# A change to a kernel

A Trainium2 kernel in raw Bass. Each change is traced through the code before it is run; then its result is given, and at the end why.

## The inputs

From the reference program:

~~~python
D_MODEL = 1024
BATCH = 1
SEQ = 128
DEPTH = 2
DEC_BATCH = 1
DEC_SEQ = 512
PAST_LEN = 128
GRID_W = 64
N_EVEN = (DEPTH + 1) // 2
N_ODD = DEPTH // 2
HEAD_DIM = 64
NA_WIDTH = D_MODEL // 2
NA_HEADS = NA_WIDTH // HEAD_DIM
WIN_ROWS = 8
WIN_COLS = 16
FN_WIDTH = D_MODEL // 2
FN_GROUP_DIM = 64
FN_GROUPS = FN_WIDTH // FN_GROUP_DIM
SG_WIDTH = D_MODEL
SG_GROUPS = 4
SG_GROUP_DIM = SG_WIDTH // SG_GROUPS
CHUNK = 128
N_EXPERTS = 16
N_EXPERT_GROUPS = 4
EXPERTS_PER_GROUP = N_EXPERTS // N_EXPERT_GROUPS
TOP_K = 2
EXPERT_FF = D_MODEL // 4
EPS = 1e-6
NEG_INF = -1e30
kernel_name = "hybrid_natten_fnet_gmlp_moe_diffusion_step"
_drawn_inputs = setup_inputs
def setup_inputs(seed: int = 0) -> dict:
    key = jax.random.key(seed)
    ks = jax.random.split(key, 32)
    def nrm(k, shape, scale):
        return jax.random.normal(k, shape, jnp.float32) * scale
    D = D_MODEL
    return {
        "x_prompt": nrm(ks[0], (BATCH, SEQ, D), 1.0),
        "x_sample": nrm(ks[1], (DEC_BATCH, DEC_SEQ, D), 1.0),
        "cache_k": nrm(ks[2], (DEC_BATCH, N_EVEN, PAST_LEN, NA_HEADS, HEAD_DIM), 1.0),
        "cache_v": nrm(ks[3], (DEC_BATCH, N_EVEN, PAST_LEN, NA_HEADS, HEAD_DIM), 1.0),
        "c": nrm(ks[4], (DEC_BATCH, D), 1.0),
        "c_ctx": nrm(ks[5], (D,), 1.0),
        "ada_w": nrm(ks[6], (DEPTH, D, 6 * D), 0.5 * D ** -0.5),
        "ada_b": nrm(ks[7], (DEPTH, 6 * D), 0.02),
        "norm1_g": 1.0 + nrm(ks[8], (DEPTH, D), 0.1),
        "norm2_g": 1.0 + nrm(ks[9], (DEPTH, D), 0.1),
        "na_w_in": nrm(ks[10], (N_EVEN, D, 3 * NA_WIDTH + FN_WIDTH), D ** -0.5),
        "na_w_out": nrm(ks[11], (N_EVEN, NA_WIDTH + FN_WIDTH, D), (NA_WIDTH + FN_WIDTH) ** -0.5),
        "q_gain": 1.0 + nrm(ks[12], (N_EVEN, HEAD_DIM), 0.1),
        "k_gain": 1.0 + nrm(ks[13], (N_EVEN, HEAD_DIM), 0.1),
        "rpb": nrm(ks[14], (N_EVEN, NA_HEADS, 2 * WIN_ROWS - 1, 2 * WIN_COLS - 1), 0.1),
        "sg_w_in": nrm(ks[15], (N_ODD, D, 2 * SG_WIDTH), D ** -0.5),
        "sg_w_out": nrm(ks[16], (N_ODD, SG_WIDTH, D), SG_WIDTH ** -0.5),
        "sg_v_gain": 1.0 + nrm(ks[17], (N_ODD, SG_WIDTH), 0.1),
        "sg_w_s": nrm(ks[18], (N_ODD, SG_GROUPS, CHUNK, CHUNK), CHUNK ** -0.5),
        "sg_b_s": 1.0 + nrm(ks[19], (N_ODD, SG_GROUPS, CHUNK), 0.1),
        "router_w": nrm(ks[20], (D, N_EXPERTS), D ** -0.5),
        "router_b": nrm(ks[21], (N_EXPERTS,), 0.01),
        "moe_w_gate": nrm(ks[22], (DEPTH, N_EXPERTS, D, EXPERT_FF), D ** -0.5),
        "moe_w_up": nrm(ks[23], (DEPTH, N_EXPERTS, D, EXPERT_FF), D ** -0.5),
        "moe_w_down": nrm(ks[24], (DEPTH, N_EXPERTS, EXPERT_FF, D), EXPERT_FF ** -0.5),
    }
def setup_inputs(seed=0):
    import zlib
    import numpy as np
    out = dict(_drawn_inputs(seed))
    spreads = {}
    factors = {'q_gain': 2.947, 'rpb': 7.827}
    for name, (base, spread) in spreads.items():
        noise = np.random.default_rng([zlib.crc32(name.encode()), seed]).standard_normal(out[name].shape)
        drawn = base * np.exp(spread * noise) if base else spread * noise
        out[name] = __import__('jax').numpy.asarray(drawn.astype(out[name].dtype))
    for name, factor in factors.items():
        out[name] = (out[name] * factor).astype(out[name].dtype)
    return out
~~~

## The kernel

This version passes the check below. Parts that the changes do not touch are left out, as marked.

~~~python
from contextlib import ExitStack
import numpy as np
import concourse.bass as bass
from concourse import mybir
F32 = mybir.dt.float32
I32 = mybir.dt.int32
ALU = mybir.AluOpType
ACT = mybir.ActivationFunctionType
AX = mybir.AxisListType.X
P = 128
D = 1024
DC = D // P
GRID_W, GRID_R = 64, 8
TT = 5
TOK = TT * P
HEADS, HD = 8, 64
E, FF = 16, 256
# ... lines 18 to 20 left out
QUARTERS = [4, 5, 4, 3, 3, 2, 3, 5, 3, 2, 2, 6, 3, 3, 2, 2]
RANK_AT = [1, 3, 4, 5, 10, 6, 2, 7, 11, 12, 0, 8, 9, 13, 14]
QUARTER_AT = [sum(QUARTERS[:i]) for i in range(E)]
NPASS = sum(QUARTERS) // 4
RANKED = E - 1
MAXOV = 12
NTILE = NPASS + MAXOV
WSLOTS = 5
PLACES = 192
# ... lines 30 to 152 left out
    banks, before, last, turn = {}, {}, {}, 0
# ... lines 154 to 164 left out
def build(nc, x_prompt, x_sample, cache_k, cache_v, c, c_ctx, ada_w, ada_b, norm1_g, norm2_g, na_w_in, na_w_out,
          q_gain, k_gain, rpb, sg_w_in, sg_w_out, sg_v_gain, sg_w_s, sg_b_s, router_w, router_b, moe_w_gate,
          moe_w_up, moe_w_down, dft, tables, mask, route_consts, y_prompt, y_sample, k_ctx, v_ctx):
    with ExitStack() as ctx:
        def sb(name, n):
            return ctx.enter_context(nc.sbuf_tensor(name, [P, n], F32))
        def sem(name):
            return ctx.enter_context(nc.semaphore(name))
# ... lines 173 to 175 left out
        UV_N = 10240
        UV, RING, BZ, PS, SM = sb("uv", UV_N), sb("ring", 9 * 2048), sb("bz", 6144), sb("ps", 2560), sb("small", 472)
        X = Xr[:, :].rearrange("p (t d) -> p t d", t=TT)
# ... lines 179 to 209 left out
        w12 = small(2 * TT).rearrange("p (s t) -> p s t", s=2)
        idx_i = small(NTILE).bitcast(I32)
# ... lines 212 to 248 left out
        ws = PS[:, 0:512].rearrange("p (g n) -> p g n", g=SG)
        wst = PS[:, 512:1024].rearrange("p (g n) -> p g n", g=SG)
        vgain = PS[:, 1024:2048]
# ... lines 252 to 254 left out
        g_b = BZ[:, 0:2048].rearrange("p (q n) -> p q n", q=2)
        sc_b = BZ[:, 2048:4096].rearrange("p (q n) -> p q n", q=2)
        sh_b = BZ[:, 4096:6144].rearrange("p (q n) -> p q n", q=2)
        tmp = [UV[:, 0:512], UV[:, 512:1024]]
        XG = UV[:, 0:3072].rearrange("p (b n) -> p b n", b=3)
# ... lines 260 to 265 stand in the diff
        assert 8416 + RC_N <= 9216
        rc_at = [0]
# ... lines 268 to 271 left out
        rank4, rank16, oi, iota, tile_lo = const(4), const(E), const(MAXOV), const(PLACES), const(NTILE)
        ranks, expert_no, first_row, room = const(RANKED), const(RANKED), const(RANKED), const(RANKED)
        rw2 = UV[:, 3200:3456].rearrange("p (q c e) -> p q c e", q=2, c=DC)
        shift_rows = UV[0:2, 3456:3472]
        shifts = UV[:, 3472:3504].rearrange("p (q e) -> p q e", q=2)
# ... lines 277 to 287 left out
        ids_i = UV[:, 9984:9984 + RANKED].bitcast(I32)
# ... lines 289 to 292 left out
        def late(n):
            ov_at[0] += n
            assert ov_at[0] <= 6144
# ... lines 296 to 302 stand in the diff
        le, ovx = late(MAXOV * E).rearrange("p (o e) -> p o e", o=MAXOV), late(1 + MAXOV)
        start, cap, excess, rank_key, rank_of, ids = late(E), late(E), late(E), late(RANKED), late(RANKED), late(RANKED)
        rank_oh, by_rank = [late(RANKED * RANKED).rearrange("p (a b) -> p a b", a=RANKED) for _ in range(2)]
        tok_low, tok_high = late(RANKED), late(RANKED)
        bank = [ctx.enter_context(nc.psum_tensor(f"bank{i}", [P, 512], F32)) for i in range(8)]
# ... lines 308 to 314 stand in the diff
        h2_rows = [dram(f"h2_rows{l}", (TOK, D)) for l in range(2)]
        y_rows = dram("y_rows", (NTILE * P, D))
# ... lines 317 to 329 left out
        x_mid, x_out = sem("x_mid"), sem("x_out")
# ... lines 331 to 337 left out
        bcast_in, bcast_g_in = sem("bcast_in"), sem("bcast_g_in")
# ... lines 339 to 345 left out
        late_onehot, late_idx_mm, late_idx_ready = sem("late_onehot"), sem("late_idx_mm"), sem("late_idx_ready")
# ... lines 347 to 349 left out
        def expert_steps(eng, body):
            for e in range(NPASS):
                body(e, e % 3, e // 3, (e - 1) // 3)
        def rounds(s):
            return len(range(s, NPASS, 3))
        v_normed, ring_free = sem("v_normed"), sem("ring_free")
        expert_in = [sem(f"expert_in{s}") for s in range(WSLOTS)]
        gathered = [sem(f"gathered{s}") for s in range(3)]
# ... lines 358 to 371 stand in the diff
        for _, reader in JOBS:
            reads[reader] += 1
# ... lines 374 to 377 left out
        def jbank(key):
            return bank[JOB_BANK[key]]
        def job_free(pe, key):
            if SAME_BANK_BEFORE[key] is not None:
# ... lines 382 to 384 left out
        def mod(layer, q, kind):
            return mod_rows[layer][kind // 2][q:q + 1, D * (kind % 2):D * (kind % 2) + D]
        def wait_mod(eng, layer, g):
            eng.wait_ge(mod_out[layer][g], 32)
        def cnd(t):
            return 0 if t == 0 else 1
# ... lines 391 to 417 left out
        def _(sp):
# ... lines 419 to 474 left out
            def load_down(layer, e, s, arrived=None):
                sp.dma_start(down_at(s), moe_w_down[layer].rearrange("e (p c) n -> e p (c n)", c=2)[e])\
                    .then_inc(x_or_down_in[s] if arrived is None else arrived, 16)
            def ranked_expert(p):
                return sp.value_load(ids_i[0:1, p - 1:p], min_val=0, max_val=E - 1)
            for layer in range(2):
# ... lines 481 to 490 left out
                for q in range(2):
                    for dst, kind in ((g_b, 2), (sc_b, 4), (sh_b, 3)):
                        sp.dma_start(dst[:, q, :], mod(layer, q, kind).to_broadcast([P, D])).then_inc(bcast_in, 16)
# ... lines 494 to 501 left out
                for p in range(1, WSLOTS):
# ... lines 503 to 506 left out
                    if p == 4:
                        sp.wait_ge(late_idx_mm, layer + 1)
                    load_gate_up(layer, ex, p)
# ... lines 510 to 517 stand in the diff
                    come = [p for p in range(WSLOTS, E) if LAST_PASS[FOLLOWS[p]] == e]
                    ex = [ranked_expert(p) for p in come]
                    sp.wait_ge(gu_mm, NPASS * layer + e + 1)
                    for p, x in zip(come, ex):
                        load_gate_up(layer, x, SLOT[p])
                    sp.wait_ge(down_mm, NPASS * layer + e + 1)
                    for p, x in zip(come, ex):
                        load_down(layer, x, SLOT[p])
# ... lines 526 to 534 stand in the diff
                def load_overflow(o):
                    s = (o + 1) % 3
                    ex = sp.value_load(over_i[0:1, o + 1:o + 2], min_val=0, max_val=E - 1)
                    load_gate_up(layer, ex, s, o_[f"in{s}"])
                    load_down(layer, ex, s, o_[f"in{s}"])
                for e in range(FIRST_OVERFLOW, NPASS):
                    refill(e)
                    sp.wait_ge(down_mm, NPASS * layer + e + 1)
                    for o, p in enumerate(OVERFLOW_AFTER):
                        if LAST_PASS[p] == e:
                            with sp.If(n_over > o):
                                load_overflow(o)
                    store_y(e, e % 3)
                for s in range(3):
                    sp.wait_ge(y_stored[s], 16 * rounds(s) * (layer + 1))
                sp.sem_inc(o_["landed"], 16)
# ... lines 551 to 558 stand in the diff
                        sp.sem_inc(o_[f"stored{s}"], 1)
                    if o + 3 < MAXOV:
                        with sp.If(n_over > o + 3):
                            sp.wait_ge(o_["down_mm"], o + 1)
                            load_overflow(o + 3)
                if layer == 0:
                    sp.wait_ge(ring_free, 1)
                    for b in (2, 3, 1, 0):
                        if b == 2:
                            sp.wait_ge(got[0], 32)
                        if b == 3:
                            sp.wait_ge(got[TT - 1], 32)
# ... lines 571 to 574 left out
            for t in range(TT):
                sp.wait_ge(x_out, TT + t + 1)
                sp.dma_start(ydst(t), X[:, t, :]).then_inc(out_done, 16)
# ... lines 578 to 580 left out
        def _(pool):
# ... lines 582 to 598 left out
            nc.gpsimd.memset(UV[:, 0:768], 0.0).then_inc(rows_zeroed, 1)
            nc.gpsimd.memset(UV[:, 7680:9984], 0.0).then_inc(rows_zeroed, 1)
# ... lines 601 to 613 left out
            nc.gpsimd.tensor_tensor(rsq, msq, nhalf.to_broadcast([P, 80]), ALU.pow).then_inc(qk_rs, 1)
# ... lines 615 to 621 left out
            for layer in range(2):
                if layer == 1:
# ... lines 624 to 626 left out
                    nc.gpsimd.tensor_tensor(rsv, msv, nhalf.to_broadcast([P, 20]), ALU.pow).then_inc(v_rs, 1)
# ... lines 628 to 634 left out
                def gather(e, s, signal):
                    nc.gpsimd.indirect_dma_start(
                        out=XG[:, s, :], out_offset=None, in_=h2_rows[layer][:, :],
                        in_offset=bass.IndirectOffsetOnAxis(ap=idx_i[:, e:e + 1], axis=0)).then_inc(signal, 16)
                for e in range(NPASS):
                    if e == 1:
                        pool.wait_ge(idx_ready, 2 * layer + 2)
                    if e >= 3:
                        pool.wait_ge(xt_mm, NPASS * layer + e - 2)
                    gather(e, e % 3, gathered[e % 3])
                pool.wait_ge(routed, layer + 1)
                n_over = pool.value_load(over_i[0:1, 0:1], min_val=0, max_val=MAXOV)
                pool.wait_ge(xt_mm, NPASS * (layer + 1))
                pool.wait_ge(late_idx_ready, layer + 1)
# ... lines 649 to 655 left out
                pool.wait_ge(ov[layer]["landed"], n_over * 16 + 16)
                pool.sem_inc(rows_zeroed, 1)
                for t in range(TT):
                    for k in range(2):
                        nc.gpsimd.indirect_dma_start(
                            out=picked_rows(t)[:, k, :], out_offset=None, in_=y_rows[:, :],
                            in_offset=bass.IndirectOffsetOnAxis(ap=slot_i[:, t, k:k + 1], axis=0))\
                            .then_inc(got[t], 16)
        @blk.scalar
        def _(act):
            def square_sum(k):
# ... lines 667 to 669 left out
                nc.scalar.activation(junk, X[:, t, :], ACT.Square, accum_out=ss[:, t:t + 1]).then_inc(sumsq, 1)
            act.dma_start(ident, route_consts[:, RC_N:RC_N + P]).then_inc(x_or_down_in[0], 16)
            for t in range(TT):
                act.dma_start(X[:, t, :], xsrc(t)).then_inc(x_or_down_in[t], 16)
# ... lines 674 to 676 left out
            act.dma_start(kgain_b, k_gain[0:1, :].to_broadcast([P, HD])).then_inc(small_in, 16)
            act.dma_start(rb, router_b.rearrange("(o e) -> o e", o=1).to_broadcast([P, E])).then_inc(small_in, 16)
# ... lines 679 to 683 left out
            for t in range(TT + 1):
# ... lines 685 to 687 left out
                if t:
                    act.wait_ge(rstd, t)
                    nc.scalar.activation(H[:, t - 1, :], X[:, t - 1, :], ACT.Copy, scale=rs[:, t - 1:t]).then_inc(normed, 1)
            def read_tile(layer, key, t):
                act.wait_ge(mod1_set, 2 * (layer + 1))
                wait_job(act, key)
                for c in range(4):
                    ins = nc.scalar.activation(HT[:, c, P * t:P * (t + 1)], jbank(key)[:, P * c:P * (c + 1)],
                                               ACT.Identity, bias=mod1[:, layer, cnd(t), 0, c:c + 1],
                                               scale=mod1[:, layer, cnd(t), 1, c:c + 1])
                ins.then_inc(job_read_act, 1)
            def read_transposes():
                read_tile(0, ("tc", 0), 0)
                for c in range(1, DC, 2):
                    key = ("t", c)
                    wait_job(act, key)
                    nc.scalar.activation(latent_out(c), by_row(jbank(key)[:, :]), ACT.Identity,
                                         bias=mod1[:, 0, 1, 0, c:c + 1],
                                         scale=mod1[:, 0, 1, 1, c:c + 1]).then_inc(job_read_act, 1)
            def copy_job(key, out, in_=None):
                wait_job(act, key)
                nc.scalar.activation(out, jbank(key)[:, :] if in_ is None else in_, ACT.Copy).then_inc(job_read_act, 1)
            def out_and_route(layer):
# ... lines 711 to 716 left out
                for t in range(TT):
# ... lines 718 to 721 left out
                    act.wait_ge(x_mid, 2 * TT * layer + 2 * (t + 1))
                    square_sum((2 * layer + 1) * TT + t)
# ... lines 724 to 757 stand in the diff
                n_over = act.value_load(over_i[0:1, 0:1], min_val=0, max_val=MAXOV)
                def read_xt_over(n, s):
                    act.wait_ge(o_["xt_mm"], n)
                    nc.scalar.activation(XT[:, s, 0:4, :], bank[0][:, :].rearrange("p (c n) -> p c n", c=4),
                                         ACT.Copy).then_inc(o_["xt_act"], 1)
                with act.If(n_over > 0):
                    read_xt_over(1, 1)
                with act.Fori(0, MAXOV // 3) as g:
                    for u in range(3):
                        o, s = 3 * g + u, (u + 1) % 3
                        with act.If(n_over > o):
                            act.wait_ge(o_["gu_mm"], o + 1)
                            nc.scalar.activation(silu_g, bank[2][:, 0:FF], ACT.Silu).then_inc(o_["silu"], 1)
                            with act.If(n_over > o + 1):
                                read_xt_over(o + 2, (s + 1) % 3)
# ... lines 773 to 786 stand in the diff
                    n = TT * b + t
                    if n == 2:
# ... lines 789 to 795 left out
                    nc.scalar.activation(H[:, t, 512 * b:512 * b + 512], jbank(key)[:, :], ACT.Copy)\
# ... lines 797 to 816 left out
            for m in range(4):
# ... lines 818 to 822 left out
                nc.scalar.activation(out[:, HALF:512], sums[:, HALF - 2:0:-1], ACT.Copy).then_inc(job_read_act, 1)
# ... lines 824 to 833 left out
            nc.scalar.activation(KT[:, :, 0:P], jbank(key)[:, :].rearrange("p (g n) -> p g n", g=4), ACT.Copy,
                                 scale=gcol[:, 1:2]).then_inc(job_read_act, 1)
# ... lines 836 to 846 left out
            act.dma_start(y_rows[NPASS * P:, :].rearrange("(p o) (b n) -> p (o b) n", p=P, n=P),
                          zeros.unsqueeze(1).to_broadcast([P, MAXOV * DC, P])).then_inc(y_zeroed, 16)
# ... lines 849 to 861 left out
                    if v >= PAIR_LAG:
                        read_pt(2 * (v - PAIR_LAG) + par)
# ... lines 864 to 872 stand in the diff
                key = ("p", 1, b, t)
                dst = V1 if b >= 2 else U1
# ... lines 875 to 893 stand in the diff
            gelu(2, 2)
            read_tile(1, ("tt", 4, 0), 4)
# ... lines 896 to 899 left out
            act.dma_start(vgain, sg_v_gain[0:1, :].to_broadcast([P, D])).then_inc(sg_in, 16)
# ... lines 901 to 906 left out
            for t in range(TT):
                for h in range(2):
                    key = ("ut", t, h)
                    copy_job(key, HT[:, 4 * h:4 * h + 4, P * t:P * (t + 1)],
# ... lines 911 to 918 stand in the diff
            def link(ins):
                steps[0] += 1
                ins.then_inc(dve_step, 1)
                dve.wait_ge(dve_step, steps[0])
            link(nc.vector.memset(nhalf, -0.5))
            for b in (5, 6):
                nc.vector.memset(bank[b][:, :], 0.0).then_inc(banks_zeroed, 1)
            def mean_square(k):
                t = k % TT
                dve.wait_ge(sumsq, k + 1)
                nc.vector.tensor_scalar(ms[:, t:t + 1], ss[:, t:t + 1], 1.0 / D, EPS, ALU.mult, ALU.add)\
                    .then_inc(meansq, 1)
# ... lines 931 to 941 left out
            def set_mod1(layer):
                dve.wait_ge(modt_mm, 2 * layer + 1)
                for q in range(2):
                    nc.vector.tensor_copy(mod1[:, layer, q, :, :].rearrange("p k c -> p (k c)"),
                                          bank[7][:, :].rearrange("p (b r) -> p b r", r=32)[:, :, q]).then_inc(mod1_set, 1)
# ... lines 947 to 952 left out
            def read_tile(layer, key, t):
                dve.wait_ge(mod1_set, 2 * (layer + 1))
                wait_job(dve, key)
                for c in range(4):
                    ins = nc.vector.tensor_scalar(HT[:, 4 + c, P * t:P * (t + 1)], jbank(key)[:, P * c:P * (c + 1)],
                                                  mod1[:, layer, cnd(t), 1, 4 + c:5 + c],
                                                  mod1[:, layer, cnd(t), 0, 4 + c:5 + c], ALU.mult, ALU.add)
                ins.then_inc(job_read_dve, 1)
# ... lines 961 to 969 left out
            def bc(a, n):
                return a.unsqueeze(2).to_broadcast([P, a.shape[1], n])
            def row(a, n):
                return a.unsqueeze(1).to_broadcast([P, n, a.shape[1]])
            def tt(out, a, b, op):
                link(nc.vector.tensor_tensor(out, a, b, op))
            def set_mod2(layer):
                dve.wait_ge(modt_mm, 2 * layer + 2)
                nc.vector.tensor_copy(mod2[layer].rearrange("p k c q -> p (k c) q"),
                                      bank[7][:, :].rearrange("p (b r) -> p b r", r=32)[:, :, 0:2]).then_inc(mod2_set, 1)
            def out_and_route(layer):
                def add_half(t, b):
# ... lines 982 to 988 left out
                    nc.vector.tensor_tensor(X[:, t, cols], X[:, t, cols], tmp[b], ALU.add).then_inc(x_mid, 1)
                    dve.wait_ge(x_mid, 2 * TT * layer + 2 * t + b + 1)
                def logits(t):
                    dve.wait_ge(logits_done, TT * layer + t + 1)
                    nc.vector.scalar_tensor_tensor(lgs[t % 2], logit_sum[:, t, :], rs[:, t:t + 1],
                                                   shifts[:, cnd(t), :], ALU.mult, ALU.add).then_inc(logits_ready, 1)
# ... lines 995 to 1020 left out
                def place(t):
# ... lines 1022 to 1024 left out
                    nc.vector.tensor_tensor(place_oh[t % 2], bc(pos2, PLACES), row(iota, 2), ALU.is_equal).then_inc(placed, 1)
# ... lines 1026 to 1037 left out
                for t in range(TT):
# ... lines 1039 to 1061 left out
                    nc.vector.tensor_tensor(H[:, t, :], H[:, t, :], sh_b[:, cnd(t), :], ALU.add).then_inc(h2_ready, 1)
# ... lines 1063 to 1069 left out
                nc.vector.tensor_copy(idx_i[:, 0:1], idx_low[:, 0:1]).then_inc(idx_ready, 1)
# ... lines 1071 to 1083 left out
                nc.vector.tensor_copy(idx_i[:, 1:NPASS], idx_pass[:, 1:NPASS]).then_inc(idx_ready, 1)
# ... lines 1085 to 1108 left out
            def route_slots(layer):
# ... lines 1110 to 1114 left out
                tt(big, big, row(delta, TT), ALU.mult)
                tt(rowno, pos, row(start, TT), ALU.add)
                tt(rowno, rowno, big, ALU.add)
                for k in range(2):
                    tt(prod, picks[:, :, k, :], rowno, ALU.mult)
                    red(sl[:, TT * k:TT * (k + 1)], prod, ALU.add)
                nc.vector.tensor_copy(slot_i, sl.rearrange("p (s t) -> p t s", s=2)).then_inc(slots_set, 1)
                tt(late_tiles, bc(sl, NTILE), row(tile_lo, 2 * TT), ALU.is_ge)
                red(hi, late_tiles, ALU.add)
                link(nc.vector.tensor_scalar(hi, hi, -1.0, None, ALU.add))
# ... lines 1125 to 1134 stand in the diff
                    dve.wait_ge(xt_mm, n)
# ... lines 1136 to 1156 stand in the diff
                route_weights(layer)
# ... lines 1158 to 1164 stand in the diff
                    nc.vector.tensor_copy(XT[:, s, 4:8, :], bank[1][:, :].rearrange("p (c n) -> p c n", c=4))\
# ... lines 1166 to 1191 stand in the diff
                for t in range(TT):
                    n = TT * b + t
# ... lines 1194 to 1197 left out
                    if n == 8:
                        dve.wait_ge(z_in, 32)
                        dve.wait_ge(ada_mm, ADA_N)
                        for y in range(3):
                            ins = nc.vector.tensor_tensor(
# ... lines 1203 to 1220 left out
            nc.vector.tensor_tensor(kout.rearrange("p (h d) -> p h d", d=HD),
                                    H[:, 0, 512:1024].rearrange("p (h d) -> p h d", d=HD),
                                    kgain_b.unsqueeze(1).to_broadcast([P, HEADS, HD]), ALU.mult).then_inc(qk_normed, 1)
            def copy_job(key, out, in_=None):
                wait_job(dve, key)
                nc.vector.tensor_copy(out, jbank(key)[:, :] if in_ is None else in_).then_inc(job_read_dve, 1)
# ... lines 1227 to 1277 left out
            for u in range(len(UNITS)):
# ... lines 1279 to 1282 left out
                if u >= NCTX:
                    hp, qt, par = UNITS[u]
                    band = jbank(("s", u))[:, 0:BAND].rearrange("p (k r) -> p k r", r=GRID_R)
                    link(nc.vector.tensor_tensor(band, band, ZM[:, 2 * hp + par, BIAS_TYPE[qt - 1], :, :], ALU.add))
# ... lines 1287 to 1292 left out
            normalise(len(UNITS) - 1)
            read_o(3)
# ... lines 1295 to 1305 stand in the diff
            for t in range(TT):
                wait_read(dve, ("p", 1, 3, t))
                link(nc.vector.tensor_tensor(sqv, V1[:, t, :], V1[:, t, :], ALU.mult))
                link(nc.vector.tensor_reduce(ssv[:, SG * t:SG * t + SG], sqv.rearrange("p (g d) -> p g d", g=SG), AX,
                                             ALU.add))
            nc.vector.tensor_scalar(msv, ssv, SG / D, EPS, ALU.mult, ALU.add).then_inc(v_ms, 1)
            dve.wait_ge(v_rs, 1)
            for t in range(TT):
                r = rsv[:, SG * t:SG * t + SG].unsqueeze(2).to_broadcast([P, SG, D // SG])
# ... lines 1315 to 1317 left out
            for t in range(TT):
                for b in range(2):
# ... lines 1320 to 1322 left out
                    for i in range(2):
                        g = 2 * b + i
                        u_ = U1[:, t, 256 * g:256 * g + 256]
                        ins = nc.vector.scalar_tensor_tensor(u_, jbank(key)[:, 256 * i:256 * i + 256], bs[:, g:g + 1],
# ... lines 1327 to 1333 left out
        def _(pe):
            mm = nc.tensor.matmul
# ... lines 1336 to 1376 left out
            def out_projection(layer):
# ... lines 1378 to 1387 left out
                def router_transposes(t, h):
                    pe.wait_ge(x_mid, 2 * TT * layer + 2 * t + h + 1)
# ... lines 1390 to 1398 left out
                def positions(t):
# ... lines 1400 to 1402 left out
                    mm(pos[:, t, :], ones, earlier, start=False, stop=True).then_inc(pos_done, 1)
# ... lines 1404 to 1448 left out
                mm(cnt, ones, both, start=False, stop=True).then_inc(pos_done, 1)
# ... lines 1450 to 1487 left out
            def experts(layer):
                base = NPASS * layer
                def arrivals(n, s, each):
                    return each * (rounds(s) * layer + n)
# ... lines 1492 to 1497 left out
                    for s, n in experts_of(e):
                        pe.wait_ge(x_or_down_in[s], (16 if s else 32) + 16 * n)
# ... lines 1500 to 1507 stand in the diff
                    pe.wait_ge(xt_act, base + e + 1)
                    pe.wait_ge(xt_dve, base + e + 1)
                    gate_up_weights(e)
                    gate_up(b, TILES[e], turn).then_inc(gu_mm, 1)
# ... lines 1512 to 1518 stand in the diff
                        nxt = (b + 1) % 3
                        pe.wait_ge(gathered[nxt], arrivals(round_ + (2 if nxt == 0 else 1), nxt, 16))
# ... lines 1521 to 1523 left out
                    pe.wait_ge(hid_done, base + e + 1)
                    hid_transposes().then_inc(hidT_mm, 1)
# ... lines 1526 to 1532 left out
                n_over = pe.value_load(over_i[0:1, 0:1], min_val=0, max_val=MAXOV)
# ... lines 1534 to 1536 left out
                with pe.Fori(0, MAXOV // 3) as g:
                    for u in range(3):
                        o, s = 3 * g + u, (u + 1) % 3
                        with pe.If(n_over > o):
# ... lines 1541 to 1544 left out
                            with pe.If(n_over > o + 1):
                                nxt = (s + 1) % 3
                                pe.wait_ge(o_[f"gathered{nxt}"], 16 * (g + (2 if u == 2 else 1)))
                                xt_transposes(nxt).then_inc(o_["xt_mm"], 1)
# ... lines 1549 to 1556 stand in the diff
            pe.wait_ge(banks_zeroed, 2)
            for b in range(3):
# ... lines 1559 to 1689 left out
            for kind, t in TILE_STEPS:
# ... lines 1691 to 1694 left out
                else:
                    wait_read(pe, ("tt", t, 0))
                    wait_read(pe, ("tt", t, 1))
# ... lines 1698 to 1756 left out
    for row in order:
# ... lines 1758 to 1783 left out
~~~

## The check

Each version is built for the chip and then run in the instruction-level simulator with its race detector on. The run must end, and the outputs must be finite and agree with the reference within bounds. A version can fail by a data race, a semaphore race, a deadlock, NaN or inf, wrong values, a read of memory that it has not written, or a refusal by the build. The simulator fills memory that was never written with NaN and refuses most reads of bytes that still belong to an earlier tile.

## Change 1, to the kernel above

~~~diff
--- before.py
+++ after.py
@@ -260,6 +260,8 @@
         XT = UV[:, 3072:6144].rearrange("p (b c n) -> p b c n", b=3, c=DC)
         YO = UV[:, 6144:9216].rearrange("p (b n) -> p b n", b=3)
         silu_g, hid, hidT = UV[:, 9216:9472], UV[:, 9472:9728], UV[:, 9728:9984].rearrange("p (c n) -> p c n", c=2)
+        row_gate = PS[:, 1024:2048]
+        row_w, row_prompt = UV[:, 10000:10000 + NTILE], UV[:, 10032:10032 + NTILE]
         def picked_rows(t):
             return UV[:, 2048 * t:2048 * (t + 1)].rearrange("p (s n) -> p s n", s=2)
         rc = UV[:, 8416:8416 + RC_N]
@@ -296,7 +298,7 @@
             return BZ[:, ov_at[0] - n:ov_at[0]]
         late_place = late(2 * TT * P).rearrange("p (k n) -> p k n", n=P)
         late_tiles = late(2 * TT * NTILE).rearrange("p (k n) -> p k n", n=NTILE)
-        late_oh = late(2 * TT * MAXOV).rearrange("p (k n) -> p k n", n=MAXOV)
+        late_oh = late(2 * TT * (NTILE + MAXOV)).rearrange("p (k n) -> p k n", n=NTILE + MAXOV)
         ovf, inc, one16, delta = late(E), late(E), late(E), late(E)
         big, rowno, prod = [late(TT * E).rearrange("p (t e) -> p t e", e=E) for _ in range(3)]
         sl, hi, lo, wsum = late(2 * TT), late(2 * TT), late(2 * TT), late(TT)
@@ -308,7 +310,7 @@
         logit_sum = bank[5][:, 0:TT * E].rearrange("p (t e) -> p t e", e=E)
         shift_mm, shift_all, cnt = bank[5][0:2, 80:96], bank[5][:, 96:128], bank[5][:, 128:144]
         pos = bank[6][:, 0:TT * E].rearrange("p (t e) -> p t e", e=E)
-        idx_all, late_idx_sum = bank[7][:, 0:2 * E], bank[7][:, 32:32 + MAXOV]
+        idx_all, late_sums = bank[7][:, 0:2 * E], bank[7][:, 96:96 + NTILE + MAXOV]
         idx_low, idx_high = idx_all[:, 0:E], idx_all[0:PLACES - P, E:2 * E]
         idx_pass = bank[7][:, 64:64 + NPASS]
         mod_rows = [[dram(f"mod{l}_{g}", (2, 2 * D)) for g in range(ADA_GROUPS)] for l in range(2)]
@@ -358,14 +360,13 @@
         y_stored = [sem(f"y_stored{s}") for s in range(3)]
         xt_mm, xt_act, xt_dve = sem("xt_mm"), sem("xt_act"), sem("xt_dve")
         gu_mm, silu_done, hid_done = sem("gu_mm"), sem("silu_done"), sem("hid_done")
-        hidT_mm, hidT_read, down_mm, y_act, y_dve = (sem("hidT_mm"), sem("hidT_read"), sem("down_mm"), sem("y_act"),
-                                                    sem("y_dve"))
+        hidT_mm, hidT_read, down_mm, y_left, y_right = (sem("hidT_mm"), sem("hidT_read"), sem("down_mm"), sem("y_left"),
+                                                    sem("y_right"))
         OVN = ["gathered0", "gathered1", "gathered2", "in0", "in1", "in2", "xt_mm", "xt_act", "xt_dve", "gu_mm",
-               "silu", "hid", "hidT_mm", "hidT_read", "down_mm", "y_act", "y_dve", "stored0", "stored1", "stored2",
+               "silu", "hid", "hidT_mm", "hidT_read", "down_mm", "y_left", "y_right", "stored0", "stored1", "stored2",
                "landed"]
         ov = [{n: sem(f"ov{l}_{n}") for n in OVN} for l in range(2)]
         got = [sem(f"got{t}") for t in range(TT)]
-        g_scaled = sem("g_scaled")
         out_done = sem("out_done")
         reads = {"act": 0, "dve": 0}
         read_after = []
@@ -510,8 +511,8 @@
                     load_down(layer, ex, p)
                 def store_y(e, s):
                     base = NPASS * layer
-                    sp.wait_ge(y_act, base + e + 1)
-                    sp.wait_ge(y_dve, base + e + 1)
+                    sp.wait_ge(y_left, base + e + 1)
+                    sp.wait_ge(y_right, base + e + 1)
                     sp.dma_start(y_rows.rearrange("(e p) n -> e p n", p=P)[e], YO[:, s, :])\
                         .then_inc(y_stored[s], 16)
                 def refill(e):
@@ -526,9 +527,6 @@
                 for e in range(FIRST_OVERFLOW):
                     refill(e)
                     store_y(e, e % 3)
-                sp.wait_ge(x_mid, 2 * TT * (layer + 1))
-                for q in range(2):
-                    sp.dma_start(g_b[:, q, :], mod(layer, q, 5).to_broadcast([P, D])).then_inc(bcast_g_in, 16)
                 sp.wait_ge(routed, layer + 1)
                 n_over = sp.value_load(over_i[0:1, 0:1], min_val=0, max_val=MAXOV)
                 o_ = ov[layer]
@@ -551,8 +549,8 @@
                 for o in range(MAXOV):
                     s = (o + 1) % 3
                     with sp.If(n_over > o):
-                        sp.wait_ge(o_["y_act"], o + 2)
-                        sp.wait_ge(o_["y_dve"], o + 2)
+                        sp.wait_ge(o_["y_left"], o + 2)
+                        sp.wait_ge(o_["y_right"], o + 2)
                         sp.dma_start(y_rows.rearrange("(e p) n -> e p n", p=P)[NPASS + o], YO[:, s, :])\
                             .then_inc(o_["landed"], 16)
                         sp.wait_ge(o_["landed"], 16 * (o + 2))
@@ -724,34 +722,25 @@
                     if t < TT - 1:
                         router_rows(t)
                 sigmoids(TT - 1)
+                for q in range(2):
+                    act.dma_start(g_b[:, q, :], mod(layer, q, 5).to_broadcast([P, D])).then_inc(bcast_g_in, 16)
             def experts(layer):
                 def read_xt(e, b, n):
                     act.wait_ge(xt_mm, n)
                     nc.scalar.activation(XT[:, b, 0:4, :], bank[0][:, :].rearrange("p (c n) -> p c n", c=4), ACT.Copy)\
                         .then_inc(xt_act, 1)
                 base = NPASS * layer
-                def read_y(e, b, round_):
-                    if round_ is not None:
-                        act.wait_ge(y_stored[b], 16 * (rounds(b) * layer + round_))
-                    act.wait_ge(down_mm, base + e + 1)
-                    nc.scalar.activation(YO[:, b, 0:512], bank[5][:, :], ACT.Copy).then_inc(y_act, 1)
                 def body(e, b, round_, round_before):
                     act.wait_ge(gu_mm, base + e + 1)
                     nc.scalar.activation(silu_g, bank[2][:, 0:FF], ACT.Silu).then_inc(silu_done, 1)
                     if e < NPASS - 1:
                         read_xt(e + 1, (b + 1) % 3, base + e + 2)
-                    if e == 1:
-                        act.wait_ge(late_onehot, layer + 1)
-                    if e > 0:
-                        read_y(e - 1, (b - 1) % 3, round_before if e > 3 else None)
                     act.wait_ge(hidT_mm, base + e + 1)
                     nc.scalar.activation(hidT, bank[4][:, 0:FF].rearrange("p (c n) -> p c n", c=2), ACT.Copy)\
                         .then_inc(hidT_read, 1)
                 read_xt(0, 0, NPASS * layer + 1)
                 expert_steps(act, body)
-                read_y(NPASS - 1, (NPASS - 1) % 3, (NPASS - 1) // 3)
                 o_ = ov[layer]
-                act.sem_inc(o_["y_act"], 1)
                 for s in range(3):
                     act.sem_inc(o_[f"stored{s}"], 1)
                 act.wait_ge(routed, layer + 1)
@@ -773,14 +762,6 @@
                             act.wait_ge(o_["hidT_mm"], o + 1)
                             nc.scalar.activation(hidT, bank[4][:, 0:FF].rearrange("p (c n) -> p c n", c=2), ACT.Copy)\
                                 .then_inc(o_["hidT_read"], 1)
-                            act.wait_ge(y_stored[s], 16 * rounds(s) * (layer + 1))
-                            act.wait_ge(o_[f"stored{s}"], g + 1)
-                            act.wait_ge(o_["down_mm"], o + 1)
-                            nc.scalar.activation(YO[:, s, 0:512], bank[5][:, :], ACT.Copy).then_inc(o_["y_act"], 1)
-            def scale_first(layer, t):
-                act.wait_ge(got[t], 32 * (layer + 1))
-                y1 = picked_rows(t)[:, 0, :]
-                nc.scalar.activation(y1, y1, ACT.Copy, scale=w12[:, 0, t:t + 1]).then_inc(g_scaled, 1)
             read_transposes()
             for b in range(2):
                 for t in range(TT):
@@ -864,9 +845,10 @@
             out_and_route(0)
             act.wait_ge(y_zeroed, 16)
             experts(0)
-            def norm_rows(t):
+            def norm_squares(t):
                 act.wait_ge(x_out, t + 1)
                 square_sum(2 * TT + t)
+            def norm_rows(t):
                 act.wait_ge(rstd, 2 * TT + t + 1)
                 nc.scalar.activation(H[:, t, :], X[:, t, :], ACT.Copy, scale=rs[:, t:t + 1]).then_inc(normed, 1)
             def gelu(b, t):
@@ -875,19 +857,19 @@
                 wait_job(act, key)
                 nc.scalar.activation(dst[:, t, 512 * (b % 2):512 * (b % 2) + 512], jbank(key)[:, :],
                                      ACT.Gelu_apprx_tanh).then_inc(job_read_act, 1)
-            scale_first(0, 0)
-            scale_first(0, 1)
+            norm_squares(0)
             norm_rows(0)
-            scale_first(0, 2)
+            norm_squares(1)
             read_tile(1, ("tt", 0, 0), 0)
             norm_rows(1)
-            scale_first(0, 3)
+            norm_squares(2)
+            read_tile(1, ("tt", 1, 0), 1)
             norm_rows(2)
-            scale_first(0, 4)
+            norm_squares(3)
             gelu(2, 0)
-            read_tile(1, ("tt", 1, 0), 1)
             read_tile(1, ("tt", 2, 0), 2)
             norm_rows(3)
+            norm_squares(4)
             gelu(2, 1)
             read_tile(1, ("tt", 3, 0), 3)
             norm_rows(4)
@@ -911,8 +893,6 @@
                              jbank(key)[:, :].rearrange("p (c n) -> p c n", c=4))
             out_and_route(1)
             experts(1)
-            for t in range(TT):
-                scale_first(1, t)
         @blk.vector
         def _(dve):
             steps = [0]
@@ -1125,10 +1105,30 @@
                 link(nc.vector.scalar_tensor_tensor(lo, hi, -float(P), sl, ALU.mult, ALU.add))
                 tt(late_place, bc(lo, P), row(iota[:, 0:P], 2 * TT), ALU.is_equal)
                 link(nc.vector.tensor_scalar(hi, hi, float(P), None, ALU.mult))
-                tt(late_oh, bc(hi, MAXOV), row(tile_lo[:, NPASS:NTILE], 2 * TT), ALU.is_equal)
+                weights, over = late_oh[:, :, 0:NTILE], late_oh[:, :, NTILE:]
+                tt(late_tiles, bc(hi, NTILE), row(tile_lo, 2 * TT), ALU.is_equal)
+                tt(weights, late_tiles, bc(w12.rearrange("p s t -> p (s t)"), NTILE), ALU.mult)
                 toks = tokid.unsqueeze(1).unsqueeze(3).to_broadcast([P, 2, TT, MAXOV])
-                oh4 = late_oh.rearrange("p (s t) n -> p s t n", s=2)
-                nc.vector.tensor_tensor(oh4, oh4, toks, ALU.mult).then_inc(late_onehot, 1)
+                nc.vector.tensor_tensor(over.rearrange("p (s t) n -> p s t n", s=2),
+                                        late_tiles[:, :, NPASS:].rearrange("p (s t) n -> p s t n", s=2), toks,
+                                        ALU.mult).then_inc(late_onehot, 1)
+            def row_tables(layer):
+                dve.wait_ge(late_idx_mm, layer + 1)
+                nc.vector.tensor_copy(idx_i[:, NPASS:NTILE], late_sums[:, NTILE:]).then_inc(late_idx_ready, 1)
+                dve.wait_ge(late_idx_ready, layer + 1)
+                link(nc.vector.tensor_copy(row_w, late_sums[:, 0:NTILE]))
+                link(nc.vector.tensor_copy(row_prompt, idx_i))
+                link(nc.vector.tensor_scalar(row_prompt, row_prompt, P - 0.5, None, ALU.is_lt))
+                dve.wait_ge(bcast_g_in, 32 * (layer + 1))
+                tt(g_b[:, 0, :], g_b[:, 0, :], g_b[:, 1, :], ALU.subtract)
+            def weigh(tile, b, left, right):
+                nc.vector.scalar_tensor_tensor(YO[:, b, 0:512], bank[5][:, :], row_w[:, tile:tile + 1],
+                                               row_gate[:, 0:512], ALU.mult, ALU.mult).then_inc(left, 1)
+                nc.vector.scalar_tensor_tensor(YO[:, b, 512:1024], bank[6][:, :], row_w[:, tile:tile + 1],
+                                               row_gate[:, 512:1024], ALU.mult, ALU.mult).then_inc(right, 1)
+            def gate_rows(tile):
+                link(nc.vector.scalar_tensor_tensor(row_gate, g_b[:, 0, :], row_prompt[:, tile:tile + 1], g_b[:, 1, :],
+                                                    ALU.mult, ALU.add))
             def experts(layer):
                 base = NPASS * layer
                 def read_xt(b, n):
@@ -1136,21 +1136,23 @@
                     nc.vector.tensor_copy(XT[:, b, 4:8, :], bank[1][:, :].rearrange("p (c n) -> p c n", c=4))\
                         .then_inc(xt_dve, 1)
                 def read_y(e, b, round_):
+                    if e:
+                        dve.wait_ge(y_right, base + e)
+                    gate_rows(e)
                     if round_ is not None:
                         dve.wait_ge(y_stored[b], 16 * (rounds(b) * layer + round_))
                     dve.wait_ge(down_mm, base + e + 1)
-                    nc.vector.tensor_copy(YO[:, b, 512:1024], bank[6][:, :]).then_inc(y_dve, 1)
+                    weigh(e, b, y_left, y_right)
                 def body(e, b, round_, round_before):
                     dve.wait_ge(silu_done, base + e + 1)
                     nc.vector.tensor_tensor(hid, silu_g, bank[2][:, FF:2 * FF], ALU.mult).then_inc(hid_done, 1)
                     if e == 0:
                         read_xt(1, base + 2)
                         route_slots(layer)
-                    if e == 3:
-                        dve.wait_ge(late_idx_mm, layer + 1)
-                        nc.vector.tensor_copy(idx_i[:, NPASS:NTILE], late_idx_sum).then_inc(late_idx_ready, 1)
                     if 0 < e < NPASS - 1:
                         read_xt((b + 1) % 3, base + e + 2)
+                    if e == 1:
+                        row_tables(layer)
                     if e > 0:
                         read_y(e - 1, (b - 1) % 3, round_before if e > 3 else None)
                 read_xt(0, base + 1)
@@ -1158,7 +1160,8 @@
                 expert_steps(dve, body)
                 read_y(NPASS - 1, (NPASS - 1) % 3, (NPASS - 1) // 3)
                 o_ = ov[layer]
-                dve.sem_inc(o_["y_dve"], 1)
+                dve.sem_inc(o_["y_left"], 1)
+                dve.sem_inc(o_["y_right"], 1)
                 n_over = dve.value_load(over_i[0:1, 0:1], min_val=0, max_val=MAXOV)
                 def read_xt_over(n, s):
                     dve.wait_ge(o_["xt_mm"], n)
@@ -1166,26 +1169,22 @@
                         .then_inc(o_["xt_dve"], 1)
                 with dve.If(n_over > 0):
                     read_xt_over(1, 1)
-                with dve.Fori(0, MAXOV // 3) as g:
-                    for u in range(3):
-                        o, s = 3 * g + u, (u + 1) % 3
-                        with dve.If(n_over > o):
-                            dve.wait_ge(o_["silu"], o + 1)
-                            nc.vector.tensor_tensor(hid, silu_g, bank[2][:, FF:2 * FF], ALU.mult)\
-                                .then_inc(o_["hid"], 1)
-                            with dve.If(n_over > o + 1):
-                                read_xt_over(o + 2, (s + 1) % 3)
-                            dve.wait_ge(y_stored[s], 16 * rounds(s) * (layer + 1))
-                            dve.wait_ge(o_[f"stored{s}"], g + 1)
-                            dve.wait_ge(o_["down_mm"], o + 1)
-                            nc.vector.tensor_copy(YO[:, s, 512:1024], bank[6][:, :]).then_inc(o_["y_dve"], 1)
+                for o in range(MAXOV):
+                    s = (o + 1) % 3
+                    with dve.If(n_over > o):
+                        dve.wait_ge(o_["silu"], o + 1)
+                        nc.vector.tensor_tensor(hid, silu_g, bank[2][:, FF:2 * FF], ALU.mult).then_inc(o_["hid"], 1)
+                        with dve.If(n_over > o + 1):
+                            read_xt_over(o + 2, (s + 1) % 3)
+                        gate_rows(NPASS + o)
+                        dve.wait_ge(y_stored[s], 16 * rounds(s) * (layer + 1))
+                        dve.wait_ge(o_[f"stored{s}"], o // 3 + 1)
+                        dve.wait_ge(o_["down_mm"], o + 1)
+                        weigh(NPASS + o, s, o_["y_left"], o_["y_right"])
             def combine(layer, t):
-                dve.wait_ge(bcast_g_in, 32 * (layer + 1))
+                dve.wait_ge(got[t], 32 * (layer + 1))
                 y1, y2 = picked_rows(t)[:, 0, :], picked_rows(t)[:, 1, :]
-                dve.wait_ge(g_scaled, TT * layer + t + 1)
-                link(nc.vector.scalar_tensor_tensor(y1, y2, w12[:, 1, t:t + 1], y1, ALU.mult, ALU.add))
-                scaled = nc.vector.tensor_tensor(y2, y1, g_b[:, cnd(t), :], ALU.mult)
-                link(scaled)
+                tt(X[:, t, :], X[:, t, :], y1, ALU.add)
                 nc.vector.tensor_tensor(X[:, t, :], X[:, t, :], y2, ALU.add).then_inc(x_out, 1)
             read_transposes()
             for b in range(2):
@@ -1295,11 +1294,15 @@
             read_o(4)
             out_and_route(0)
             experts(0)
-            for t in range(TT):
+            combine(0, 0)
+            mean_square(2 * TT)
+            combine(0, 1)
+            read_tile(1, ("tt", 0, 1), 0)
+            mean_square(2 * TT + 1)
+            for t in range(2, TT):
                 combine(0, t)
                 mean_square(2 * TT + t)
-                if t:
-                    read_tile(1, ("tt", t - 1, 1), t - 1)
+                read_tile(1, ("tt", t - 1, 1), t - 1)
             read_tile(1, ("tt", TT - 1, 1), TT - 1)
             dve.wait_ge(sg_in, 48)
             wait_job(dve, ("tt", TT - 1, 1))
@@ -1500,8 +1503,8 @@
                 def sums(e, b):
                     pe.wait_ge(hidT_read, base + e + 1)
                     if e > 0:
-                        pe.wait_ge(y_act, base + e)
-                        pe.wait_ge(y_dve, base + e)
+                        pe.wait_ge(y_left, base + e)
+                        pe.wait_ge(y_right, base + e)
                     down_weights(e)
                     down(TILES[e], turn).then_inc(down_mm, 1)
                 def body(e, b, round_, _):
@@ -1512,7 +1515,7 @@
                     if e == 1:
                         pe.wait_ge(late_onehot, layer + 1)
                         for k in range(2 * TT):
-                            last = mm(late_idx_sum, late_place[:, k, :], late_oh[:, k, :], start=k == 0,
+                            last = mm(late_sums, late_place[:, k, :], late_oh[:, k, :], start=k == 0,
                                       stop=k == 2 * TT - 1)
                         last.then_inc(late_idx_mm, 1)
                     if e < NPASS - 1:
@@ -1549,8 +1552,8 @@
                             pe.wait_ge(o_["hid"], o + 1)
                             hid_transposes().then_inc(o_["hidT_mm"], 1)
                             pe.wait_ge(o_["hidT_read"], o + 1)
-                            pe.wait_ge(o_["y_act"], o + 1)
-                            pe.wait_ge(o_["y_dve"], o + 1)
+                            pe.wait_ge(o_["y_left"], o + 1)
+                            pe.wait_ge(o_["y_right"], o + 1)
                             down(ALL, lambda _: s).then_inc(o_["down_mm"], 1)
                 pe.sem_inc(ring_free, 1)
             pe.wait_ge(cond_silu, 1)
~~~

### Trace

1. Hunks in order.
- Names: `row_gate` = PS 1024:2048; `row_w` = UV 10000:10025; `row_prompt` = UV 10032:10057.
- `late_oh` grows from 12 to 37 columns per k.
- `late_sums` = bank 7, columns 96:133.
- `y_act`/`y_dve` become `y_left`/`y_right`; `g_scaled` goes.
- SP: waits renamed; the kind-5 load of `g_b` moves to the ACT queue.
- ACT: `read_y`, `scale_first` and the wait on `late_onehot` go; layer-1 squares, norms and tile reads are reordered.
- DVE: the one-hot carries weights; `row_tables`, `gate_rows` and `weigh` are new; overflow is unrolled; `combine` becomes two adds.
- PE: waits renamed, wider late matmul.

2. Sizes. `sum(QUARTERS)` = 52, so NPASS = 13, NTILE = 25 and `rounds` = 5, 4, 4. `row_prompt` ends at 10057, below 10240. `ids_i` ends at 9999, so it misses `row_w`. The late growth is 250 columns. The printed late pieces come to about 3017 columns; from a start at 2048 they would end near 5065, below 6144. The starting value of `ov_at` is left out, so whether the region could touch `g_b` (0:2048) cannot be settled.

3. One-hot and matmul. `weights` is `late_tiles * w12` at k = s*5+t, the same order as `sl` and `w12` ("s t"). `over` is tile columns 13..24 times the token id. `late_place[:, k, :]` is 128 wide, giving 128 output partitions; 37 columns fit one bank. `start=k == 0` clears bank 7's written bits, not data, as the Trainium skill's PSUM page says. `idx_pass` was already copied out before `late_onehot`. The weight write is linked and the other signals `late_onehot`; PE waits for it. `route_weights(layer)` precedes `expert_steps`, so `w12` exists before `route_slots`. Each output row belongs to one token choice, so `row_w[lo, tile]` is its weight and is zero on padding.

4. `row_tables` at e = 1. Can it deadlock? DVE first issues hid for pass 1 and reads XT of pass 2, then waits for `late_idx_mm`. PE issues the late matmuls in body 1 after its wait for `late_onehot`, set in DVE body 0. PE's wait for `y_left >= base+1` belongs to `sums(1)`, after `sums(0)`, which needs none. No cycle is visible. `row_prompt` copies all of `idx_i`. Columns 1..12 are ordered because POOL waits on `idx_ready` before gather 1, whose data leads to `xt_mm`, which DVE has waited for. Columns 13..24 are covered by `late_idx_ready`. Ids 0..127 compare below 127.5 and select q = 0, as `cnd(0)` does.

5. `g_b` load on ACT. ACT has waited for `x_mid >= 10*(layer+1)`, so kind-2 reads of `g_b` are over. Is `mod(layer, q, 5)` ready without a printed wait in ACT? Kind 5 lies in group 2, as does kind 4, which SP loads into `sc_b` on `bcast_in` together with the `g_b` load. DVE's `bcast_in` wait is left out; it has to cover `g_b` before `x_mid`, and a full count there orders group 2 too. Two DMAs of 16 give 32 per layer, matching `32 * (layer + 1)`. The sum is diff*prompt + g[1], the right gate.

6. Main loop, `read_y`. e = 0: `gate_rows(0)` linked, `down_mm` 1, two writes of YO. e = 6: waits `y_right >= base+6`, so the preceding weigh is finished before `row_gate` is rewritten; YO reuse waits `y_stored`. e = 12: the same with base+12. PE's `sums(e)` waits for both counts before touching banks 5 and 6. Each `scalar_tensor_tensor` of `weigh` has one PSUM tensor input, which the skill allows.

7. Overflow. `gate_rows(NPASS + o)` has no direct wait for the previous weigh. Is the rewrite of `row_gate` unsafe? For o = 0 the previous reader is weigh(12); `silu` count 1 follows `xt_dve` count 1 through PE, and DVE raises that one after weigh(12), so it is covered. For o = 1 the chain through PE covers only weighs before tile 13. So from o = 1 on this is a same-engine write after read, ordered by DVE's queue alone. The Trainium skill's VectorE page calls that engine strict FIFO, with the next op not starting until the pipe empties, and its warning concerns read after write. No reader takes a value too early here: `gate_rows` is linked before `weigh`. The silicon ordering holds; the detector's treatment remains a residual risk, and only if `n_over` is above 1.

8. Overflow counts. `sem_inc` gives 1 on each count, PE waits o+1, SP waits o+2. `o // 3 + 1` equals the former `g + 1`. Consistent.

9. `row_gate` against `vgain`. The `vgain` DMA sits on ACT after waits on `x_out`, which follow all layer-0 weighs. Layer-1 `gate_rows` comes after DVE's own V normalisation. `row_w` lies in `picked_rows(4)`, 8192:10240; POOL gathers only after `landed`, which follows the last `y_right`. Other users of these PS and UV columns are left out.

10. Removed ACT wait on `late_onehot`. It kept ACT's YO writes off routing constants (8416 on, inside YO slot 2). DVE now writes YO itself after its own `route_slots`, and its first write follows `late_idx_mm`. Closed.

11. Layer-1 start. DVE `mean_square(12)` needs `norm_squares(2)`, which ACT issues after `norm_rows(1)`; that needs `rstd` 12, from `mean_square(11)`, already passed. `mean_square(13)` needs squares(3), after `norm_rows(2)`; `mean_square(14)` needs squares(4), after `gelu(2, 0)` and tile 2. No cycle. `gelu(2, 0)` now follows `x_out >= 4`, later than before. ACT now reads ("tt",1,0) before ("p",1,2,0), while `read_after` counts reads in JOBS order. The list is left out. If it keeps the old order, a wait for the p read could be met by the tt read; the p step for tile 1 waits for a count that covers both, so only an earlier reuse of that bank would hurt. Not decidable here.

12. `combine` waits `got[t] >= 32*(layer+1)`, the first add is linked, the second signals `x_out`. Rows are already weighted and gated, so the algebra matches.

13. Weighing. No certain fault appears. The riskiest new access is `gate_rows` rewriting `row_gate`: `dve.wait_ge(y_right, base + e)` closes it in the main loop, and only queue order between overflow tiles. The reordered job reads come next. The forecast is a pass, with a data race as the main alternative.

Verdict before the run: it passes the check (chance of passing: 66 in 100).

### Result

The version deadlocked.

~~~text
DeadlockException: Deadlock detected!
simulate(): machine quiescent with 16 timeline(s) still parked — deadlock:
  core 0 I-1935: parked on SemWait { wait: SyncWait { sync_type: semaphore, id: 139, ant_name: Some("meansq"), wait_mode: sem_ge_imm, wait_value: Some(11), wait_reg: None }, receive_overhead_ns: 35 }
  core 0 I-2758: parked on SemWait { wait: SyncWait { sync_type: semaphore, id: 143, ant_name: Some("x_out"), wait_mode: sem_ge_imm, wait_value: Some(1), wait_reg: None }, receive_overhead_ns: 4 }
  core 0 I-4387: parked on SemWait { wait: SyncWait { sync_type: semaphore, id: 145, ant_name: Some("dve_step"), wait_mode: sem_ge_imm, wait_value: Some(230), wait_reg: None }, receive_overhead_ns: 7 }
[cut]
~~~

## Trying a fix

The printed part of the cut message shows `dve_step` short of 230, `x_out` short of 1 and `meansq` short of 11. `norm_squares(0)` waits for that `x_out`, so DVE has not completed `combine(0, 0)`; the `meansq` waiter is likely the layer-1 norm. `link` raises `steps[0]` while the code is built. The change's `gate_rows(NPASS + o)` calls `link` under `dve.If(n_over > o)`: twelve steps are counted per layer, but only `n_over` increments happen. The first link of `combine` therefore waits for a count out of reach. A repair must supply one increment per skipped step; doing so when `n_over < o + 1` needs no new semaphore and no idle gate computation. The rewrite of `row_gate` between overflow tiles also needs a wait for the preceding `weigh`, or an explicit drain; the patch adds a wait after pass 12 too.

~~~diff
--- before.py
+++ after.py
@@ -1161,4 +1161,5 @@
                 read_y(NPASS - 1, (NPASS - 1) % 3, (NPASS - 1) // 3)
                 o_ = ov[layer]
+                dve.wait_ge(y_right, base + NPASS)
                 dve.sem_inc(o_["y_left"], 1)
                 dve.sem_inc(o_["y_right"], 1)
@@ -1177,4 +1178,5 @@
                         with dve.If(n_over > o + 1):
                             read_xt_over(o + 2, (s + 1) % 3)
+                        dve.wait_ge(o_["y_right"], o + 1)
                         gate_rows(NPASS + o)
                         dve.wait_ge(y_stored[s], 16 * rounds(s) * (layer + 1))
@@ -1182,4 +1184,6 @@
                         dve.wait_ge(o_["down_mm"], o + 1)
                         weigh(NPASS + o, s, o_["y_left"], o_["y_right"])
+                    with dve.If(n_over < o + 1):
+                        dve.sem_inc(dve_step, 1)
             def combine(layer, t):
                 dve.wait_ge(got[t], 32 * (layer + 1))
~~~

Each overflow turn now adds exactly one to `dve_step`, taken or skipped, so `combine` can start in both layers. The new `y_right` waits count increments already issued by DVE: 13 per layer in the main loop, then the extra one plus one per earlier overflow tile. They form no cycle. The remaining risks are the reordered ACT reads of step 11, which this deadlock could have hidden, and left-out users of the new columns. Chance of passing: 77 in 100.

The patched version passed the check.

The run confirms that balancing `dve_step` ends the deadlock; the patched version was not run on a chip. It cures the fault, and change 1 stays whole. "A repair must supply one increment per skipped step" is too narrow: signalling the gate step on a count used only inside its block would also do. The two `y_right` waits were not tested alone, so their need is unproven; they give up queueing `row_gate` behind the preceding `weigh`.

## Why change 1 failed

Rule, from the code: a wait for a build-time count may stand only where every path that reaches it has made that many increments, or something else supplies the rest. `steps[0]` grows once per `link` call while the kernel is built, whichever way the run-time `If` goes. Before the change the printed overflow block signalled only semaphores such as `o_["hid"]`, whose counts are waited for under the same `n_over` conditions, and called no `link`. A chip would hang as well, because nothing else supplies the missing increments.

The trace in hindsight. Step 7 stood on the faulty line. It says "`gate_rows` is linked before `weigh`" and counts that as safety, without asking what `link` does when its block is skipped. Step 8 checked the `y_left`, `y_right` and `stored` counts, and left out `dve_step`. The printed `steps[0] += 1` beside `with dve.If(n_over > o)` shows the mismatch. Step 12 passed over the `tt` in `combine` that hangs.

Step 7 also claimed more than its source gives with "The silicon ordering holds". The words "strict FIFO" for this engine stand on the Trainium skill's TensorE and PSUM pages, and its VectorE page says that an op that is not held starts earlier. Queue order alone is thus thin ground for rewriting `row_gate` behind a `weigh`. Whether the checker would object was not run; the patched version waits on `y_right` first. The sums NPASS 13, NTILE 25 and 3017 late columns recount correctly.

To carry over. When a change moves or adds a helper that counts semaphore steps in Python inside a run-time `If`, compare the count after the block with the increments made when the block is skipped. A later unconditional wait for that count hangs if the skipped path makes fewer increments and nothing else supplies the rest.
